# A change to a kernel

A Trainium2 kernel in Tile. Each change is traced through the code before it is run; then its result is given, and at the end why.

## The inputs

From the reference program:

~~~python
D_MODEL = 1024
BATCH = 1
SEQ = 256
DEPTH = 2
N_ATTN_HEADS = 8
ATTN_HEAD_DIM = 64
ATTN_WIDTH = N_ATTN_HEADS * ATTN_HEAD_DIM
MOBA_BLOCK = 256
MOBA_TOPK = 3
Q_CHUNK = 16
CONV_WIDTH = 512
CONV_K = 3
N_BRANCH = 2
SPLIT_SIZES = (ATTN_WIDTH, ATTN_WIDTH, ATTN_WIDTH, CONV_WIDTH, CONV_WIDTH, CONV_WIDTH, D_MODEL, D_MODEL)
IN_COLS = sum(SPLIT_SIZES)
SPLIT_POINTS = tuple(int(s) for s in np.cumsum(SPLIT_SIZES)[:-1])
PEER_HEADS = 8
PEER_NKEYS = 128
PEER_EXPERTS = PEER_NKEYS * PEER_NKEYS
PEER_DKEY = 256
PEER_HALF = PEER_DKEY // 2
PEER_TOPK = 16
PEER_TOK_CHUNK = 128
NORM_EPS = 1e-6
MASK_VALUE = -1e30
kernel_name = "hybrid_moba_shortconv_peer_adaln"
_drawn_inputs = setup_inputs
def setup_inputs(seed: int = 0) -> dict:
    key = jax.random.key(seed)
    ks = jax.random.split(key, 16)
    L, D = DEPTH, D_MODEL
    def nrm(k, shape, s):
        return jax.random.normal(k, shape, jnp.float32) * s
    return {
        "x": nrm(ks[0], (BATCH, SEQ, D), 1.0),
        "c": nrm(ks[1], (BATCH, D), 1.0),
        "norm1_g": 1.0 + nrm(ks[2], (L, D), 0.02),
        "norm2_g": 1.0 + nrm(ks[3], (L, D), 0.02),
        "w_ada": nrm(ks[4], (L, D, 6 * D), 0.5 * D ** -0.5),
        "b_ada": nrm(ks[5], (L, 6 * D), 0.02),
        "w_in": nrm(ks[6], (L, D, IN_COLS), D ** -0.5),
        "conv_w": nrm(ks[7], (L, CONV_K, CONV_WIDTH), CONV_K ** -0.5),
        "w_attn_proj": nrm(ks[8], (L, ATTN_WIDTH, D), ATTN_WIDTH ** -0.5),
        "w_conv_proj": nrm(ks[9], (L, CONV_WIDTH, D), CONV_WIDTH ** -0.5),
        "w_out": nrm(ks[10], (L, D, D), D ** -0.5),
        "w_query": nrm(ks[11], (L, D, PEER_HEADS * PEER_DKEY), D ** -0.5),
        "sub_keys": nrm(ks[12], (L, PEER_HEADS, 2, PEER_NKEYS, PEER_HALF), PEER_HALF ** -0.5),
        "expert_u": nrm(ks[13], (L, PEER_EXPERTS, D), D ** -0.5),
        "expert_v": nrm(ks[14], (L, PEER_EXPERTS, D), PEER_HEADS ** -0.5),
        "final_g": 1.0 + nrm(ks[15], (D,), 0.02),
    }
def setup_inputs(seed=0):
    import zlib
    import numpy as np
    out = dict(_drawn_inputs(seed))
    spreads = {}
    factors = {}
    for name, (base, spread) in spreads.items():
        noise = np.random.default_rng([zlib.crc32(name.encode()), seed]).standard_normal(out[name].shape)
        drawn = base * np.exp(spread * noise) if base else spread * noise
        out[name] = __import__('jax').numpy.asarray(drawn.astype(out[name].dtype))
    for name, factor in factors.items():
        out[name] = (out[name] * factor).astype(out[name].dtype)
    return out
~~~

## The kernel

This version passes the check below. Parts that the changes do not touch are left out, as marked.

~~~python
from collections import deque
from contextlib import ExitStack
import concourse.bass as bass
import concourse.tile as tile
from concourse import mybir
from concourse._compat import with_exitstack
F32 = mybir.dt.float32
F32R = mybir.dt.float32r
BF = mybir.dt.bfloat16
F16 = mybir.dt.float16
U32 = mybir.dt.uint32
AF = mybir.ActivationFunctionType
OP = mybir.AluOpType
AX = mybir.AxisListType
DEPTH, S, D = 2, 256, 1024
NT = S // 128
KD = D // 128
NH, HD = 8, 64
EPS = 1e-6
BIG = 3.0e32
LOW = -3.0e38
TB = 4
NE = 128
NROWS = 7
GROUPS = ("U0", "U1", "V0", "U2", "V1", "U3", "V2", "V3")
AHEAD = 2
NRAW, NRAW0 = 3, 5
NFIRST = (6, 2)
START = "cuuccvcuccvcc"
SPOTS = [int((i + 0.5) * 19 / 16) for i in range(16)]
LAGS = (4, 3, 2, 1, 0)
WAIT = (4, 0)
WARM = (3, 6, 6)
LEAD = 4
POOL_START, POOL_MIX, POOL_PROJ = 0.5, (0.45, 0.3), 0.34
def f(ap):
    return ap.bitcast(F32)
@with_exitstack
def body(ctx: ExitStack, tc: tile.TileContext, d: dict, out: bass.AP):
    nc = tc.nc
    V, A, G, T = nc.vector, nc.scalar, nc.gpsimd, nc.tensor
    cst = ctx.enter_context(tc.tile_pool(name="cst", bufs=1))
    strm = ctx.enter_context(tc.tile_pool(name="strm", bufs=3))
    work = ctx.enter_context(tc.tile_pool(name="work", bufs=1))
    split = {}
    def open_split():
        split["stack"] = ExitStack()
        split["w"] = split["stack"].enter_context(tc.tile_pool(name="split", bufs=1))
    def open_h():
        split["h"] = split["stack"].enter_context(tc.tile_pool(name="hid", bufs=1))
    open_split()
    open_h()
    psum = ctx.enter_context(tc.tile_pool(name="psum", bufs=1, space=bass.MemoryType.PSUM))
    ctx.enter_context(tc.manual_schedule())
    def mm_ps(shape):
        return psum.tile(shape, F32, name="mm", bufs=2)
    def w_ps(shape):
        return psum.tile(shape, F32, name="wp", bufs=2)
    def y_ps(shape):
        return psum.tile(shape, F32, name="yp", bufs=4)
    groups = []
    def pairs(kind, ap, n):
        for u in range(0, n, 2):
            groups.append((kind, [(slice(0, 2), ap[u:u + 2].rearrange("u p c -> p u c"))]))
    def ada_pair(l, r, m):
        a = d["w_adat"]
        return (("col", l, r, m), [(slice(0, 1), a[l, r, m]), (slice(1, 2), a[l, r + 1, m])])
    def ada_rows(l, r, k):
        a = d["w_adag"][l, r].rearrange("(k p) c -> k p c", p=128)
        return (("row", l, r, k), [(slice(0, 2), a[k:k + 2].rearrange("u p c -> p u c"))])
    def weave(main, extra, spots):
        extra = deque(extra)
        res = []
        for i, g in enumerate(main):
            res.append(g)
            if extra and i in spots:
                res.append(extra.popleft())
        assert not extra
        return res
    def take_groups():
        g = list(groups)
        groups.clear()
        return g
    stream = []
    for l in range(DEPTH):
        n = NFIRST[l]
        pairs("qk", d["w_qk"][l, :n], n)
        pairs("v", d["w_v"][l], 4)
        pairs("qk", d["w_qk"][l, n:], 8 - n)
        pairs("conv", d["w_cv"][l], 12)
        pairs("gate", d["w_gt"][l], 16)
        for u in range(4):
            groups.append(("proj", [(slice(0, 1), d["w_ap"][l][u:u + 1].rearrange("u p c -> p u c")),
                                    (slice(1, 2), d["w_cp"][l][u:u + 1].rearrange("u p c -> p u c"))]))
        a = take_groups()
        ex = [ada_rows(l, r, k) for r in range(2) for k in range(0, KD, 2)]
        if l == 0:
            cols = [ada_pair(0, 0, m) for m in range(KD)]
            parts = {"c": cols, "u": a[:n // 2], "v": a[n // 2:n // 2 + 2]}
            a = a[n // 2 + 2:]
            start = [parts[ch].pop(0) for ch in START]
            assert not any(parts.values())
            ex = [ada_pair(0, 2, m) for m in range(KD)] + ex
            a = start + weave(a, ex, SPOTS)
        else:
            ex = [ada_pair(l, 2, m) for m in range(KD)] + ex
            a = weave(a, ex, [4 + int(i * 20 / 16) for i in range(16)])
        stream += a
        pairs("out", d["w_out"][l].rearrange("(k p) c -> k p c", p=128), 8)
        pairs("query", d["w_query"][l], 16)
        stream += take_groups()
        u_ap = d["expert_u"][l]
        v_ap = d["expert_v"][l].rearrange("(i j) c -> j i c", j=128)
        for kind, src in (("U", u_ap), ("V", v_ap)):
            for u in range(0, NE, 2):
                groups.append((kind, [(slice(0, 2), src[u:u + 2].rearrange("u p c -> p u c"))]))
        a = take_groups()
        ex = [ada_pair(l + 1, 0, m) for m in range(KD)] if l + 1 < DEPTH else []
        stream += weave(a, ex, [int((i + 0.5) * NE / len(ex)) for i in range(len(ex))])
    state = {"dma": 0, "unit": 0, "out": 0, "out0": 0, "v": 0}
    raws = {}
    early = ExitStack()
    first = early.enter_context(tc.tile_pool(name="first", bufs=1))
    def load_ahead():
        while state["dma"] < len(stream):
            kind, parts = stream[state["dma"]]
            if state["dma"] < len(START):
                if state["out0"] == NRAW0:
                    return
                t = first.tile([128, 2, D], F32, name="raw0", bufs=NRAW0)
                state["out0"] += 1
            elif state["out"] < NRAW:
                t = strm.tile([128, 2, D], F32, name="raw", bufs=NRAW)
                state["out"] += 1
            else:
                return
            for s, ap in parts:
                nc.sync.dma_start(t[:, s], ap)
            raws[state["dma"]] = t
            state["dma"] += 1
    xt = cst.tile([128, NT, D], F32, name="xt")
    cbc = cst.tile([128, D], F32, name="cbc")
    xh = first.tile([128, KD, S], F32, name="xh")
    crow = xh[:, 0:4].rearrange("p k s -> p (k s)")
    V.memset(crow, 0.0)
    nc.sync.dma_start(crow[0:1], d["c"])
    for t in range(NT):
        nc.sync.dma_start(xt[:, t], d["x"][t * 128:(t + 1) * 128])
    ss = cst.tile([128, 16], F32, name="ss")
    eps = cst.tile([128, 1], F32, name="eps")
    V.memset(eps, EPS)
    A.activation(ss[:, 15:16], eps, AF.Sqrt)
    bcol = cst.tile([128, DEPTH, 4, KD], F32, name="bcol")
    nc.scalar.dma_start(bcol, d["b_ada"])
    ngc = cst.tile([128, DEPTH, 2, KD], F32, name="ngc")
    nc.scalar.dma_start(ngc, d["norm_g"])
    ccol = cst.tile([128, KD], F32, name="ccol")
    nc.scalar.dma_start(ccol, d["c_col"])
    cw = cst.tile([128, DEPTH, 4, 3], F32, name="cw")
    nc.scalar.dma_start(cw, d["conv_w"])
    load_ahead()
    ones = cst.tile([128, 128], F32, name="ones")
    V.memset(ones, 1.0)
    def distances(dist):
        G.iota(dist[:, :128], pattern=[[-1, 128]], base=0, channel_multiplier=1, allow_small_or_imprecise_dtypes=True)
        G.iota(dist[:, 128:], pattern=[[-1, 256]], base=128, channel_multiplier=1, allow_small_or_imprecise_dtypes=True)
    dist = first.tile([128, 384], F32, name="dist")
    distances(dist)
    ident = cst.tile([128, 128], F32, name="ident")
    V.tensor_scalar(ident, dist[:, :128], 0.0, None, op0=OP.is_equal)
    iot = cst.tile([128, 512], BF, name="iot")
    G.iota(iot, pattern=[[1, 512]], base=0, channel_multiplier=0, allow_small_or_imprecise_dtypes=True)
    iotf = cst.tile([128, 128], F32, name="iotf")
    G.iota(iotf, pattern=[[1, 128]], base=0, channel_multiplier=0, allow_small_or_imprecise_dtypes=True)
    io16 = cst.tile([128, 16], BF, name="io16")
# ... lines 176 to 180 left out
    adac = cst.tile([128, DEPTH, 4, KD], F32, name="adac")
    acol = cst.tile([128, DEPTH, 2, KD], F32, name="acol")
    later = []
    def after(n, fn):
        later.append([n, fn])
    def tick():
        due = [x for x in later if x[0] <= 0]
        for x in due:
            later.remove(x)
            x[1]()
        for x in later:
            x[0] -= 1
    acc_of = {}
    def gate_begin(l, r):
        acc = work.tile([128, D], F32, name=f"acc{r}")
        G.memset(acc, 0.0)
        nc.gpsimd.dma_start(acc[0:1], d["b_gate"][l, r:r + 1])
        acc_of[l, r] = acc
    def gate_row(pool, l, r):
        acc = acc_of.pop((l, r))
        g = pool.tile([128, D], F32, name="row")
        for q in range(2):
            ps = w_ps([128, 512])
            T.matmul(ps, ones, acc[:, q * 512:(q + 1) * 512], start=True, stop=True)
            A.activation(g[:, q * 512:(q + 1) * 512], ps, AF.Copy)
        return g
    def ada_unit(kind, o, raw):
        what, l, r, k = kind
        if what == "row":
            acc = acc_of[l, r]
            V.scalar_tensor_tensor(acc, raw, ccol[:, k + o:k + o + 1], acc, op0=OP.mult, op1=OP.add)
            return
        col = adac[:, l, r + o, k:k + 1]
        V.scalar_tensor_tensor(raw, raw, 1.0, cbc, op0=OP.mult, op1=OP.mult, accum_out=col)
# ... lines 215 to 219 left out
    done = set()
    ready = deque()
    more = {"pool": None, "n": 0}
    pol = {"pool": 0.0, "acc": 0.0}
    def l_engine():
        pol["acc"] += pol["pool"]
        if pol["acc"] >= 0.999:
            pol["acc"] -= 1.0
            return G
        return V
    def next_unit():
        i = state["unit"]
        if i >= 2 * len(stream):
            return False
        g, o = divmod(i, 2)
        kind = stream[g][0]
        if kind in ("query", "U", "V"):
            return False
        raw = raws[g][:, o]
        state["unit"] += 1
        if o == 1:
            raws.pop(g)
            state["out0" if g < len(START) else "out"] -= 1
        if isinstance(kind, tuple):
            ada_unit(kind, o, raw)
            load_ahead()
            return True
        state["v"] += kind == "v"
        if g < len(START) and (kind == "qk" or state["v"] == 3):
            h = first.tile([128, D], F32R, name="wh0", bufs=NFIRST[0] + 1)
            lo = first.tile([128, D], F32R, name="wl0", bufs=NFIRST[0] + 1)
        else:
            src = split["w"]
            if more["pool"] is not None:
                src = (split["w"],) * 3 + (more["pool"],) * 2
                src = src[more["n"] % 5]
                more["n"] += 1
            h = src.tile([128, D], F32R, name="wh", bufs=3 if src is split["w"] else 2)
            lo = src.tile([128, D], F32R, name="wl", bufs=3 if src is split["w"] else 2)
        A.activation(h, raw, AF.Copy)
        ready.append((kind, h, lo))
        if o == 1:
            load_ahead()
        l_engine().tensor_tensor(lo, raw, f(h), op=OP.subtract)
        return True
    def dense(kind):
        while isinstance(stream[state["unit"] // 2][0], tuple):
            next_unit()
        g = state["unit"] // 2
        assert stream[g][0] == kind and state["unit"] % 2 == 0
        return raws[g]
    def dense_done():
        raws.pop(state["unit"] // 2)
        state["unit"] += 2
        state["out"] -= 1
        load_ahead()
    bg = deque()
    credit = [0.0]
    def fill(budget):
        credit[0] = min(credit[0] + budget, 3000.0)
        while bg and credit[0] > 0:
            cost = next(bg[0], -1)
            if cost is None:
                return
            if cost < 0:
                bg.popleft()
            else:
                credit[0] -= cost
    def unit(kind):
        n = AHEAD + (2 if more["pool"] is not None and kind != "out" else 0)
        while len(ready) < n + 1 and next_unit():
            pass
        return take(kind)
    def take(kind):
        k, h, lo = ready.popleft()
        assert k == kind, (k, kind)
        return h, lo
    def step(ps, h, lo, mh, ml, k, first, last):
        c = slice(k * 128, (k + 1) * 128)
        T.matmul(ps, h[:, c], mh[:, k], start=first, stop=False)
        T.matmul(ps, h[:, c], ml[:, k], start=False, stop=False)
        T.matmul(ps, lo[:, c], mh[:, k], start=False, stop=last)
    def still(ps, h, lo, mh, ml, nk):
        for k in range(nk):
            step(ps, h, lo, mh, ml, k, k == 0, k == nk - 1)
    def warm_sqrt():
        A.activation(ss[:, 15:16], eps, AF.Sqrt)
    def square(pool, t, q, e=None):
        s = pool.tile([128, 512], BF, name="sq", bufs=2)
        x, a = xt[:, t, q * 512:(q + 1) * 512], ss[:, 2 * t + q:2 * t + q + 1]
        if e is None:
            A.activation(s, x, AF.Square, scale=D ** -0.5, accum_out=a)
        else:
            e.scalar_tensor_tensor(s, x, 1.0 / D, x, op0=OP.mult, op1=OP.mult, accum_out=a)
    def turned(xps, t, q):
        for k in range(4 * q, 4 * q + 4):
            T.transpose(xps[k // 2][:, k % 2, t * 128:(t + 1) * 128], xt[:, t, k * 128:(k + 1) * 128], ident)
    def keep_warm(n):
        if n:
            ps = y_ps([128, 512])
            for _ in range(n):
                T.matmul(ps, iot[:, :128], iot, start=True, stop=True)
    def turned_ps():
        return [mm_ps([128, 2, S]) for _ in range(2)] + [w_ps([128, 2, S]) for _ in range(2)]
    def finish(pool, ys, row, kind, last):
        ws = [unit(kind), take(kind)]
        for t in range(NT):
            for i, (sh, sl) in enumerate(last):
                across(ys, sh, sl, *ws[i], False, i == 1, [t])
            if t:
                while len(ready) < 2 and next_unit():
                    pass
            update(pool, ys, row, t, None, range(NT)[-1])
        return turn_x()
    def update(pool, ys, row, t, xg_fg, last_t, ops=()):
        for q in range(2):
            tmp = pool.tile([128, 512], F32, name="tmp", bufs=2)
            c = slice(q * 512, (q + 1) * 512)
            V.tensor_tensor(tmp, ys[2 * t + q], row[:, c], op=OP.mult)
            for _ in range(2):
                if ops:
                    ops.popleft()()
            V.tensor_tensor(xt[:, t, c], xt[:, t, c], tmp, op=OP.add)
            if ops:
                ops.popleft()()
            square(pool, t, q)
            if xg_fg is not None:
                xg, fg = xg_fg
                e = V if t == last_t and q else G
                e.tensor_tensor(xg[:, t, c], xt[:, t, c], fg[:, c], op=OP.mult)
    def turn_x(order=(0, 1)):
        xps = turned_ps()
        for t in order:
            for q in range(2):
                if t == order[1] and q:
                    keep_warm(WARM[0])
                turned(xps, t, q)
        keep_warm(WARM[1])
        return xps
    def scale(xg, t, y, *engines):
        for q, e in enumerate(engines):
            c = slice(q * 512, (q + 1) * 512)
            if e is A:
                A.activation(xg[:, t, c], xg[:, t, c], AF.Copy, scale=y)
            else:
                e.tensor_scalar(xg[:, t, c], xg[:, t, c], y, None, op0=OP.mult)
        nc.sync.dma_start(out[t * 128:(t + 1) * 128], xg[:, t])
    def rstd_ops(a, b):
        v, y, z = ss[:, 4 + a:4 + b], ss[:, 6 + a:6 + b], ss[:, 8 + a:8 + b]
        return y, deque([
            lambda: V.scalar_tensor_tensor(v, ss[:, 2 * a:2 * b:2], EPS, ss[:, 2 * a + 1:2 * b:2], op0=OP.add, op1=OP.add),
            lambda: A.activation(z, v, AF.Sqrt),
            lambda: V.reciprocal(y, z),
            lambda: V.scalar_tensor_tensor(z, y, -0.5, v, op0=OP.mult, op1=OP.mult),
            lambda: V.tensor_tensor(z, z, y, op=OP.mult),
            lambda: V.scalar_tensor_tensor(y, z, 1.5, y, op0=OP.add, op1=OP.mult)])
    def rstd():
        y, ops = rstd_ops(0, NT)
        for i, op in enumerate(ops):
            op()
            if i == 1:
                while 1 < len(ready) < 3 and next_unit():
                    pass
        return y
    def rms_row(between=lambda: None):
        dg = work.tile([128, NT, 128], F32, name="dg")
        y = rstd()
        for t in range(NT):
            if t:
                A.activation(dg[:, t], ident, AF.Copy, scale=y[:, t:t + 1])
            else:
                V.tensor_scalar(dg[:, t], ident, y[:, t:t + 1], None, op0=OP.mult)
        ps = y_ps([128, S])
        for t in range(NT):
            T.matmul(ps[:, t * 128:(t + 1) * 128], ones, dg[:, t], start=True, stop=True)
        between()
# ... lines 396 to 398 left out
    def first_norm(xps):
        rr = rms_row(lambda: [next_unit() for _ in range(2)])
        for j in range(KD // 2):
            V.tensor_tensor(xh[:, 2 * j:2 * j + 2], xps[j], rr[:, None].to_broadcast([128, 2, S]), op=OP.mult)
        hh = split["h"].tile([128, KD, S], F32R, name="hh")
        hl = split["h"].tile([128, KD, S], F32R, name="hl")
        n = NFIRST[0]
        ws, reach, nv = [], [], 0
        pss = [(y_ps if i < 4 else mm_ps)([128, S]) for i in range(n)]
        vp = [w_ps([128, 512]) for _ in range(NT)]
        k = 0
        def shift(k):
            a, b = acol[:, 0, 0, k:k + 1], adac[:, 0, 0, k:k + 1]
            z = work.tile([128, S], F32, name="hf", bufs=4)
            A.activation(hh[:, k], xh[:, k], AF.Identity, bias=b, scale=a)
            A.activation(z, xh[:, k], AF.Identity, bias=b, scale=a)
            (V if k == KD - 1 else G).tensor_tensor(hl[:, k], z, f(hh[:, k]), op=OP.subtract)
        def products(nu, nk):
            new = [(i, x) for i in range(nu) for x in range(reach[i], nk)]
            for i, x in new:
                h, lo = (w[:, x * 128:(x + 1) * 128] for w in ws[i])
                T.matmul(pss[i], h, hh[:, x], start=(x == 0), stop=False)
                T.matmul(pss[i], lo, hh[:, x], start=False, stop=False)
            for i, x in new:
                h = ws[i][0][:, x * 128:(x + 1) * 128]
                T.matmul(pss[i], h, hl[:, x], start=False, stop=(x == KD - 1))
                reach[i] = x + 1
# ... lines 426 to 449 left out
    def v_unit(vp, hh, hl, h, lo, u):
        for kk in range(2):
            k = 2 * u + kk
            for t in range(NT):
                ts = slice(t * 128, (t + 1) * 128)
                c = slice(kk * 512, (kk + 1) * 512)
                T.matmul(vp[t], hh[:, k, ts], h[:, c], start=(k == 0), stop=False)
                T.matmul(vp[t], hh[:, k, ts], lo[:, c], start=False, stop=False)
                T.matmul(vp[t], hl[:, k, ts], h[:, c], start=False, stop=(k == KD - 1))
    def norm(l, w, kind, xps):
        rr = rms_row()
        keep_warm(WARM[2])
        hh = split["h"].tile([128, KD, S], F32R, name="hh")
        hl = split["h"].tile([128, KD, S], F32R, name="hl")
        ws, pss = [], []
        def products(k, low):
            if not ws:
                while len(ready) < 2:
# ... lines 468 to 477 left out
        def shift(k):
            z = work.tile([128, S], F32, name="hf", bufs=4)
            V.scalar_tensor_tensor(z, xps[k // 2][:, k % 2], acol[:, l, w, k:k + 1], rr, op0=OP.mult, op1=OP.mult)
            b = adac[:, l, 2 * w, k:k + 1]
            if k == 0:
                V.tensor_scalar(hh[:, k], z, b, None, op0=OP.add)
            else:
                A.activation(hh[:, k], z, AF.Identity, bias=b)
                if k % 2:
                    A.activation(z, z, AF.Identity, bias=b)
            return z, b
# ... lines 489 to 502 left out
    def norm_full(l, xps, hf):
        rr = rms_row()
        keep_warm(WARM[2])
        raw = dense("query")
        pss = [y_ps([128, S]) for _ in range(2)]
        for k in range(KD):
            z = work.tile([128, S], F32, name="hf", bufs=4)
            V.scalar_tensor_tensor(z, xps[k // 2][:, k % 2], acol[:, l, 1, k:k + 1], rr, op0=OP.mult, op1=OP.mult)
            A.activation(hf[:, k], z, AF.Identity, bias=adac[:, l, 2, k:k + 1])
            for x in range(2):
                T.matmul(pss[x], raw[:, x, k * 128:(k + 1) * 128], hf[:, k], start=(k == 0), stop=(k == KD - 1))
        dense_done()
        return pss
    def mixer(pool, l, hh, hl, pss, vp=None):
        more["pool"], more["n"] = pool, 0
        qT = pool.tile([128, 4, S], F32, name="qT")
        kT = pool.tile([128, 4, S], F32, name="kT")
        def qk_done(b, ps):
            if b % 2:
                A.activation(kT[:, b // 2], ps, AF.Copy)
            else:
                A.activation(qT[:, b // 2], ps, AF.Copy, scale=HD ** -0.5)
# ... lines 525 to 527 left out
        dist = pool.tile([128, 384], F32, name="dist")
# ... lines 529 to 533 left out
        yah = pool.tile([128, 4, S], F32R, name="yah")
        yal = pool.tile([128, 4, S], F32R, name="yal")
        P, PT, PV = {}, {}, {}
        both = ((0, slice(0, 128)), (1, slice(128, 384)))
        def scores(n):
            b, o = divmod(n, 2)
            r = slice(o * 64, o * 64 + 64)
            ps = y_ps([128, 384])
            T.matmul(ps[:, :128], qT[r, b, :128], kT[r, b, :128], start=True, stop=True)
            T.matmul(ps[:, 128:], qT[r, b, 128:], kT[r, b], start=True, stop=True)
            p = pool.tile([128, 384], F32, name="p", bufs=5)
            st = pool.tile([128, 6], F32, name="st", bufs=5)
            P[n] = (p, st)
            V.scalar_tensor_tensor(p, dist, -2.0 ** -(n + 1), ps, op0=OP.mult, op1=OP.add)
            for t, c in both:
                V.tensor_reduce(st[:, t:t + 1], p[:, c], axis=AX.X, op=OP.max, negate=True)
        def exps(n):
            p, st = P[n]
            for t, c in both:
                A.activation(p[:, c], p[:, c], AF.Exp, bias=st[:, t:t + 1], accum_out=st[:, 2 + t:3 + t])
            V.reciprocal(st[:, 4:6], st[:, 2:4])
        def share(n):
            p, st = P[n]
            for t, c in both:
                A.activation(p[:, c], p[:, c], AF.Copy, scale=st[:, 4 + t:5 + t])
        def turn(n):
            ps = y_ps([128, 384])
            for i in range(3):
                T.transpose(ps[:, i * 128:(i + 1) * 128], P[n][0][:, i * 128:(i + 1) * 128], ident)
            PT[n] = pool.tile([128, 384], F32, name="pt", bufs=2)
            A.activation(PT[n], ps, AF.Copy)
            P.pop(n)
        def values(n):
            b, o = divmod(n, 2)
            if o == 0:
                PV[b] = y_ps([128, S])
            ps = PV[b][o * 64:o * 64 + 64]
            c = slice(n * 64, n * 64 + 64)
            T.matmul(ps, vt[:, 0, c], PT[n][:, :256], start=True, stop=False)
            T.matmul(ps[:, 128:], vt[:, 1, c], PT[n][:, 256:], start=False, stop=True)
            PT.pop(n)
            if o == 1:
                A.activation(yah[:, b], PV[b], AF.Copy)
                V.tensor_tensor(yal[:, b], PV[b], f(yah[:, b]), op=OP.subtract)
        steps = iter(range(-WAIT[l], 40))
        def attend():
            i = next(steps)
            for lag, fn in zip(LAGS, (values, turn, share, exps, scores)):
                if 0 <= i - lag < NH:
                    fn(i - lag)
        vt = pool.tile([128, NT, 512], F32, name="vt")
# ... lines 585 to 598 left out
        ych = pool.tile([128, 4, S], F32R, name="ych")
        ycl = pool.tile([128, 4, S], F32R, name="ycl")
        zt = pool.tile([128, 4, S + 2], F32, name="zt")
        V.memset(zt[:, :, 0:2], 0.0)
        bt, ct = None, None
        for i in range(12):
# ... lines 605 to 609 left out
            if kind == 0:
                bt = pool.tile([128, S], F32, name="bt", bufs=2)
                A.activation(bt, ps, AF.Copy)
            elif kind == 1:
                ct = pool.tile([128, S], F32, name="ct", bufs=1)
                A.activation(ct, ps, AF.Copy)
            else:
                V.tensor_tensor(zt[:, b, 2:], ps, ct, op=OP.mult)
                yc = pool.tile([128, S], F32, name="yc", bufs=2)
# ... lines 619 to 622 left out
                def parts(b=b, yc=yc):
                    A.activation(ych[:, b], yc, AF.Copy)
                    V.tensor_tensor(ycl[:, b], yc, f(ych[:, b]), op=OP.subtract)
                after(1, parts)
            tick()
        gt = pool.tile([128, 16, S], F32, name="gt")
# ... lines 629 to 636 left out
        mh = pool.tile([128, KD, S], F32R, name="mh")
        ml = pool.tile([128, KD, S], F32R, name="ml")
        for u in range(4):
            pr = []
            for yh, yl in ((yah, yal), (ych, ycl)):
                h, lo = unit("proj")
                ps = mm_ps([128, 2, S]) if yh is yah else w_ps([128, 2, S])
                for m in range(2):
                    still(ps[:, m], h[:, m * 512:(m + 1) * 512], lo[:, m * 512:(m + 1) * 512], yh, yl, 4)
# ... lines 646 to 655 left out
        load_keys(l, 4)
        row = None
        ys = [y_ps([128, 512]) for _ in range(4)]
        for k in range(KD - 2):
            h, lo = unit("out")
            if k == 4:
                row = gate_row(pool, l, 0)
                warm_sqrt()
            across(ys, mh[:, k], ml[:, k], h, lo, k == 0, False)
            tick()
        pol["pool"] = 1.0
        more["pool"] = None
        return finish(pool, ys, row, "out", [(mh[:, k], ml[:, k]) for k in (KD - 2, KD - 1)])
    def across(ys, sh, sl, h, lo, first, last, ts=range(NT)):
        for t in ts:
            ts = slice(t * 128, (t + 1) * 128)
            for q in range(2):
                c = slice(q * 512, (q + 1) * 512)
                T.matmul(ys[2 * t + q], sh[:, ts], h[:, c], start=first, stop=False)
                T.matmul(ys[2 * t + q], sh[:, ts], lo[:, c], start=False, stop=False)
                T.matmul(ys[2 * t + q], sl[:, ts], h[:, c], start=False, stop=last)
    def route(pool, t, q, s4, sel, l, idx):
        tv = pool.tile([128, 4, 16], F32, name="tv", bufs=2)
        ti = pool.tile([128, 4, 16], U32, name="ti", bufs=2)
# ... lines 680 to 687 left out
        tf = pool.tile([128, 4, 16], BF, name="tf", bufs=2)
# ... lines 689 to 694 left out
        bv = pool.tile([128, 2, 16], F32, name="bv", bufs=2)
        bp = pool.tile([128, 2, 16], U32, name="bp", bufs=2)
# ... lines 697 to 708 left out
        pos = pool.tile([128, 2, 32], U32, name="pos", bufs=2)
# ... lines 710 to 712 left out
        posf = pool.tile([128, 2, 32], BF, name="posf", bufs=2)
# ... lines 714 to 716 left out
        for x in range(2):
            oh = pool.tile([128, 2, 16, 16], BF, name="oh")
# ... lines 719 to 724 left out
        if idx is not None:
            e = pool.tile([128, 32], F32, name="ei", bufs=2)
            V.tensor_scalar(e, sel[:, 0, cols], 128.0, float(l * 128 * NE), op0=OP.mult, op1=OP.add)
            V.tensor_tensor(e, e, sel[:, 1, cols], op=OP.add)
            V.tensor_copy(idx[:, cols], e)
            yield 400
    def shares(pool, sel, heads):
        n = heads.stop - heads.start
        g = sel[:, 2, 16 * heads.start:16 * heads.stop].rearrange("p (n k) -> p n k", n=n)
        sm = pool.tile([128, 8], F32, name="sm", bufs=2)
        V.tensor_reduce(sm[:, :n], g, axis=AX.X, op=OP.add)
        V.reciprocal(sm[:, :n], sm[:, :n])
        V.tensor_tensor(g, g, sm[:, :n, None].to_broadcast([128, n, 16]), op=OP.mult)
    def factors(sel, iT, jT, gT):
        for i, o in enumerate((iT, jT, gT)):
            ps = w_ps([128, 128])
            T.transpose(ps, sel[:, i], ident)
            if i:
                V.tensor_copy(o, ps)
            else:
                V.tensor_scalar(o, ps, -1.0, None, op0=OP.mult)
    keys = deque()
    def load_keys(l, n):
        keys.append(work.tile([128, 4, 128], F32, name="sk", bufs=2))
        nc.scalar.dma_start(keys[-1], d["sub_keys"][l][:, n:n + 4])
    def query(l, hf, pss, pool, got, step):
        pend = None
        banks = {}
        def score(n, qs):
            if n % 4 == 0:
                for t in range(NT):
                    banks[t] = w_ps([128, 4, 128])
                banks["k"] = keys.popleft()
            for t in range(NT):
                T.matmul(banks[t][:, n % 4], qs[:, t * 128:(t + 1) * 128], banks["k"][:, n % 4],
                         start=True, stop=True)
            if n % 4 == 3:
                for t in (1, 0):
                    s4 = pool.tile([128, 4, 128], F32, name=f"sc{t}", bufs=4 - 2 * t)
                    A.activation(s4, banks[t], AF.Copy)
                    got(t, n // 4, s4)
        for n in range(16):
            if n < 2:
                ps = pss[n]
            else:
                raw = dense("query")
                ps = mm_ps([128, S])
                for k in range(KD):
                    T.matmul(ps, raw[:, n % 2, k * 128:(k + 1) * 128], hf[:, k], start=(k == 0), stop=(k == KD - 1))
                if n % 2:
                    dense_done()
            qs = pool.tile([128, S], F32, name="qs", bufs=2)
            A.activation(qs, ps, AF.Copy)
            if pend:
                score(*pend)
            pend = (n, qs)
            if n in (6, 10):
                load_keys(l, n + 2)
            tick()
            step(n)
        score(*pend)
    def experts(es, xp, l, hf, pss):
        sel = [xp.tile([128, 3, 128], F32, name=f"sel{t}") for t in range(NT)]
        idx = xp.tile([128, 128], U32, name="idx")
        av = xp.tile([128, 128], F32, name="av")
        cv = xp.tile([128, 128], F32, name="cv")
        y1 = xp.tile([128, D], F32, name="y1")
        h1 = xp.tile([128, D], F32, name="h1")
        iT = xp.tile([128, 128], F32, name="iT")
        jT = xp.tile([128, 128], F32, name="jT")
        gT = xp.tile([128, 128], F32, name="gT")
        rp = es.enter_context(tc.tile_pool(name="route", bufs=1, side="right"))
        rows = {"U": d["expert_rows"].rearrange("l e c -> (l e) c"), "V": d["expert_v"].rearrange("l e c -> (l e) c")}
        for q in range(2):
            ps = y_ps([128, 512])
            for k in range(4):
                T.transpose(ps[:, k * 128:(k + 1) * 128], hf[:, 4 * q + k, 128:], ident)
            A.activation(h1[:, q * 512:(q + 1) * 512], ps, AF.Copy)
        tasks = deque((g[0], int(g[1]), s) for g in GROUPS for s in range(32))
        flying = deque()
        routed = set()
        ready_c = set()
        ys = []
        seen = {"dve": False}
        def issue():
            while tasks and len(flying) < NROWS and tasks[0][1] in routed:
                kind, q, s = tasks.popleft()
                t = xp.tile([128, D], F32, name="rows", bufs=NROWS)
                s += 32 * q
                G.indirect_dma_start(out=t, out_offset=None, in_=rows[kind],
                                     in_offset=bass.IndirectOffsetOnAxis(ap=idx[:, s:s + 1], axis=0))
                flying.append((kind, q, s, t))
        def weights(q):
            if q not in ready_c:
                ready_c.add(q)
                c = slice(32 * q, 32 * q + 32)
                shares(rp, sel[1], slice(2 * q, 2 * q + 2))
                V.tensor_tensor(cv[:, c], cv[:, c], sel[1][:, 2, c], op=OP.mult)
        def use():
            if not flying:
                return
            kind, q, s, t = flying.popleft()
            if kind == "U":
                V.scalar_tensor_tensor(t, t, 1.0, h1, op0=OP.mult, op1=OP.mult, accum_out=av[:, s:s + 1])
                if s % 32 == 31:
                    c = slice(32 * q, 32 * q + 32)
                    after(6, lambda: A.activation(cv[:, c], av[:, c], AF.Gelu_apprx_tanh))
                    after(9, lambda: weights(q))
            else:
                assert q in ready_c
                if seen["dve"]:
                    V.scalar_tensor_tensor(y1, t, cv[:, s:s + 1], y1, op0=OP.mult, op1=OP.add)
                else:
                    V.tensor_scalar(y1, t, cv[:, s:s + 1], None, op0=OP.mult)
                    seen["dve"] = True
            issue()
        scores = {}
        def route_all():
            for t in (1, 0):
                for q in range(4):
                    while (t, q) not in scores:
                        yield None
                    yield from route(rp, t, q, scores.pop((t, q)), sel[t], l, idx if t else None)
                    if t:
                        routed.add(q)
            for _ in range(3):
                yield None
            shares(rp, sel[0], slice(0, 8))
            yield 600
            factors(sel[0], iT, jT, gT)
            yield 1500
        def got(t, q, s4):
            scores[t, q] = s4
        def step(n):
            fill(2600)
            issue()
            if n >= 9:
                use()
        bg.append(route_all())
        query(l, hf, pss, rp, got, step)
        issue()
        hs = ExitStack()
        hot = hs.enter_context(tc.tile_pool(name="hot", bufs=1))
        ah = es.enter_context(tc.tile_pool(name="acth", bufs=1, side="right")).tile([128, 64, 128], F32, name="ah")
        low = ExitStack()
        al = low.enter_context(tc.tile_pool(name="actl", bufs=1, side="right")).tile([128, 64, 128], F32, name="al")
        halves = (al, ah)
        def onehots(half, b):
            p = hot.tile([128, TB, 128], F32, name="hp", bufs=3)
            q = hot.tile([128, TB, 64], F32, name="hq", bufs=3)
            for i in range(TB):
                t = b * TB + i
                A.activation(p[:, i], iotf, AF.Abs, bias=iT[:, t:t + 1])
                V.tensor_scalar(q[:, i], iotf[:, 64 * half:64 * half + 64], jT[:, t:t + 1], gT[:, t:t + 1],
                                op0=OP.is_equal, op1=OP.mult)
            A.activation(p, p, AF.Relu, bias=1.0, scale=-1.0)
            return p, q
        def weigh(half):
            on = deque()
            nb = 128 // TB
            for b in range(nb + 1):
                if b < nb:
                    on.append(onehots(half, b))
                if b:
                    p, q = on.popleft()
                    ps = w_ps([128, TB, 64])
                    for t in range(TB):
                        T.matmul(ps[:, t], p[:, t], q[:, t], start=True, stop=True)
                    a = halves[half][:, :, (b - 1) * TB:b * TB]
                    V.tensor_tensor(a, a, ps.rearrange("p t j -> p j t"), op=OP.mult)
                yield
        weighing = weigh(0)
        done, begun = [0], [0]
        for e in range(0, NE, 4):
            ps = mm_ps([128, 4, 128])
            for u in range(0, 4, 2):
                raw = dense("U")
                for x in range(2):
                    for k in range(KD):
                        T.matmul(ps[:, u + x], raw[:, x, k * 128:(k + 1) * 128], hf[:, k, :128],
                                 start=(k == 0), stop=(k == KD - 1))
                    if bg:
                        fill(1350)
                    elif e >= 64:
                        i = e + u + x
                        while done[0] < 33 and done[0] * (NE - begun[0]) < 34 * (i + 1 - begun[0]):
                            next(weighing, None)
                            done[0] += 1
                    if bg or e < 64:
                        begun[0] = e + u + x + 1
                    use()
                    tick()
                dense_done()
            A.activation(halves[e // 64][:, e % 64:e % 64 + 4], ps, AF.Gelu_apprx_tanh)
        for _ in weighing:
            pass
        weighing = weigh(1)
        ys.extend(y_ps([128, 512]) for _ in range(2))
        ys.extend(y1[:, q * 512:(q + 1) * 512] for q in range(2))
        row = fg = None
        left = len(tasks) + len(flying)
        for e in range(0, NE, 2):
            if e == 64:
                for _ in weighing:
                    pass
                low.close()
                hs.close()
                if l + 1 < DEPTH:
                    open_split()
                tail = es.enter_context(tc.tile_pool(name="tail", bufs=1))
                if l + 1 == DEPTH:
                    fg = tail.tile([128, D], F32, name="fg")
                    nc.scalar.dma_start(fg, bass.AP(tensor=d["final_g"].tensor, offset=d["final_g"].offset,
                                                    ap=[[0, 128], [1, D]]))
            if e == 112:
                row = gate_row(tail, l, 1)
            if e == 122:
                assert not flying and not tasks
                warm_sqrt()
                xg = None
                if fg is not None:
                    xg = tail.tile([128, NT, D], F32, name="xg"), fg
                update(tail, ys, row, 1, xg, 0)
                if xg:
                    z, ops = rstd_ops(1, 2)
                    for op in ops:
                        op()
                    scale(xg[0], 1, z, V, A)
            raw = dense("V")
            for x in range(2):
                i = e + x
                for q in range(2):
                    T.matmul(ys[q], halves[i // 64][:, i % 64], raw[:, x, q * 512:(q + 1) * 512],
                             start=(i == 0), stop=(i == NE - 1))
                if x:
                    next(weighing, None)
                while len(tasks) + len(flying) > left * (1 - (i + 1) / 118):
                    if not flying:
                        break
                    use()
                tick()
            dense_done()
        if xg:
            y, ops = rstd_ops(0, 1)
            update(tail, ys, row, 0, xg, 0)
            for op in ops:
                op()
            scale(xg[0], 0, y, V, A)
            es.close()
            return None
        pol["pool"] = 1.0
        while len(ready) < 2 and next_unit():
            pass
        update(tail, ys, row, 0, None, 0)
        xps = turn_x((1, 0))
        es.close()
        return xps
    for t in range(NT):
        for q in range(2):
            square(first, t, q)
    xps = turned_ps()
    for t in range(NT):
        for q in range(2):
            turned(xps, t, q)
    pol["pool"] = POOL_START
    for l in range(DEPTH):
        if l:
            open_h()
        h = norm(l, 0, "qk", xps) if l else first_norm(xps)
        gate_begin(l, 0)
        gate_begin(l, 1)
        early.close()
        pol["pool"] = POOL_MIX[l]
        with ExitStack() as es:
            xps = mixer(es.enter_context(tc.tile_pool(name="mix", bufs=1)), l, *h)
        es = ExitStack()
        xp = es.enter_context(tc.tile_pool(name="exp", bufs=1, side="right"))
        hf = xp.tile([128, KD, S], F32, name="hfull")
        split["stack"].close()
        xps = experts(es, xp, l, hf, norm_full(l, xps, hf))
def lay_out(i):
    import numpy as np
    def c(a):
        return np.ascontiguousarray(a)
    L = DEPTH
    w = np.asarray(i["w_in"])
    ada = np.asarray(i["w_ada"]).reshape(L, D, 6, D)
    ab = np.asarray(i["b_ada"]).reshape(L, 6, D)
    def blocks(a, n):
        return a.reshape(L, KD, 128, n, 128).transpose(0, 3, 2, 1, 4).reshape(L, n, 128, D)
    def proj(a):
        a = np.asarray(a).reshape(L, 4, 128, 4, 2, 128).transpose(0, 3, 2, 4, 1, 5)
        return a.reshape(L, 4, 128, D)
    r = {
        "x": np.asarray(i["x"]).reshape(S, D),
        "c": np.asarray(i["c"]),
        "c_col": np.asarray(i["c"]).reshape(KD, 128).T,
        "norm_g": np.stack([np.asarray(i["norm1_g"]), np.asarray(i["norm2_g"])], 1).reshape(L, 2, KD, 128).transpose(3, 0, 1, 2),
        "w_adat": ada[:, :, [0, 1, 3, 4]].reshape(L, D, 4, KD, 128).transpose(0, 2, 3, 4, 1),
        "w_adag": ada[:, :, [2, 5]].transpose(0, 2, 1, 3),
        "b_ada": ab[:, [0, 1, 3, 4]].reshape(L, 4, KD, 128).transpose(3, 0, 1, 2),
        "b_gate": ab[:, [2, 5]],
        "w_qk": blocks(w[:, :, :1024], 8).reshape(L, 2, 4, 128, D).transpose(0, 2, 1, 3, 4).reshape(L, 8, 128, D),
        "w_v": w[:, :, 1024:1536].reshape(L, 4, 2, 128, 512).transpose(0, 1, 3, 2, 4).reshape(L, 4, 128, D),
        "w_cv": w[:, :, 1536:3072].reshape(L, KD, 128, 3, 4, 128).transpose(0, 4, 3, 2, 1, 5).reshape(L, 12, 128, D),
        "w_gt": blocks(w[:, :, 3072:], 16),
        "conv_w": np.asarray(i["conv_w"]).reshape(L, 3, 4, 128).transpose(3, 0, 2, 1),
        "w_ap": proj(i["w_attn_proj"]),
        "w_cp": proj(i["w_conv_proj"]),
        "w_out": np.asarray(i["w_out"]),
        "w_query": blocks(np.asarray(i["w_query"]), 16),
        "sub_keys": np.asarray(i["sub_keys"]).reshape(L, 16, 128, 128).transpose(0, 3, 1, 2),
        "expert_u": np.asarray(i["expert_u"]).reshape(L, 128, 128, KD, 128).transpose(0, 2, 4, 3, 1).reshape(L, 128, 128, D),
        "expert_v": np.asarray(i["expert_v"]),
        "expert_rows": np.asarray(i["expert_u"]),
        "final_g": np.asarray(i["final_g"]).reshape(1, D),
    }
    return {k: c(a) for k, a in r.items()}
def build(arrays):
    import concourse.bacc as bacc
    nc = bacc.Bacc("TRN2", target_bir_lowering=False, num_devices=1)
    d = {}
    for k, a in arrays.items():
        d[k] = nc.dram_tensor(f"in_{k}_dram", a.shape, mybir.dt.from_np(a.dtype), kind="ExternalInput").ap()
    o = nc.dram_tensor("out_0_dram", (S, D), F32, kind="ExternalOutput").ap()
    with tile.TileContext(nc) as tc:
        body(tc, d, o)
    return nc
def kernel(**inputs):
    from concourse.bass_utils import run_bass_kernel_spmd as run
    arrays = lay_out(inputs)
    nc = build(arrays)
    r = run(nc, [{f"in_{k}_dram": a for k, a in arrays.items()}], core_ids=[0])
    return r.results[0]["out_0_dram"].reshape(1, S, D)
~~~

## The check

Each version is built for the chip and then run in the instruction-level simulator with its race detector on. The run must end, and the outputs must be finite and agree with the reference within bounds. A version can fail by a data race, a semaphore race, a deadlock, NaN or inf, wrong values, a read of memory that it has not written, or a refusal by the build. The simulator fills memory that was never written with NaN and refuses most reads of bytes that still belong to an earlier tile. Tile gives a tile its slot at its first write; tiles of one tag take their slots in the order in which the code first writes them, while other ready work may be reordered; a deadlock over slots is found when the kernel is built.

## Change 1, to the kernel above

~~~diff
--- before.py
+++ after.py
@@ -21,18 +21,18 @@
 LOW = -3.0e38
 TB = 4
 NE = 128
+LAST = 10
 NROWS = 7
 GROUPS = ("U0", "U1", "V0", "U2", "V1", "U3", "V2", "V3")
 AHEAD = 2
 NRAW, NRAW0 = 3, 5
 NFIRST = (6, 2)
 START = "cuuccvcuccvcc"
-SPOTS = [int((i + 0.5) * 19 / 16) for i in range(16)]
 LAGS = (4, 3, 2, 1, 0)
 WAIT = (4, 0)
 WARM = (3, 6, 6)
 LEAD = 4
-POOL_START, POOL_MIX, POOL_PROJ = 0.5, (0.45, 0.3), 0.34
+POOL_START, POOL_MIX, POOL_PROJ = 0.5, (0.6, 0.4), 0.34
 def f(ap):
     return ap.bitcast(F32)
 @with_exitstack
@@ -68,12 +68,12 @@
     def ada_rows(l, r, k):
         a = d["w_adag"][l, r].rearrange("(k p) c -> k p c", p=128)
         return (("row", l, r, k), [(slice(0, 2), a[k:k + 2].rearrange("u p c -> p u c"))])
-    def weave(main, extra, spots):
+    def weave(main, extra, first=0):
         extra = deque(extra)
-        res = []
+        res, n, m = [], len(extra), len(main) - first
         for i, g in enumerate(main):
             res.append(g)
-            if extra and i in spots:
+            while extra and (n - len(extra)) * m < (i + 1 - first) * n:
                 res.append(extra.popleft())
         assert not extra
         return res
@@ -101,12 +101,17 @@
             start = [parts[ch].pop(0) for ch in START]
             assert not any(parts.values())
             ex = [ada_pair(0, 2, m) for m in range(KD)] + ex
-            a = start + weave(a, ex, SPOTS)
         else:
             ex = [ada_pair(l, 2, m) for m in range(KD)] + ex
-            a = weave(a, ex, [4 + int(i * 20 / 16) for i in range(16)])
+        pairs("out", d["w_out"][l].rearrange("(k p) c -> k p c", p=128), 8)
+        a += take_groups()
+        if l + 1 < DEPTH:
+            ex += [ada_pair(l + 1, 0, m) for m in range(KD)]
+        if l == 0:
+            a = start + weave(a, ex)
+        else:
+            a = weave(a, ex, 4)
         stream += a
-        pairs("out", d["w_out"][l].rearrange("(k p) c -> k p c", p=128), 8)
         pairs("query", d["w_query"][l], 16)
         stream += take_groups()
         u_ap = d["expert_u"][l]
@@ -114,11 +119,23 @@
         for kind, src in (("U", u_ap), ("V", v_ap)):
             for u in range(0, NE, 2):
                 groups.append((kind, [(slice(0, 2), src[u:u + 2].rearrange("u p c -> p u c"))]))
-        a = take_groups()
-        ex = [ada_pair(l + 1, 0, m) for m in range(KD)] if l + 1 < DEPTH else []
-        stream += weave(a, ex, [int((i + 0.5) * NE / len(ex)) for i in range(len(ex))])
+        stream += take_groups()
     state = {"dma": 0, "unit": 0, "out": 0, "out0": 0, "v": 0}
     raws = {}
+    place = {}
+    for i, g in enumerate(stream):
+        if g[0] == "U":
+            place[i] = place.get(i - 1, -1) + 1
+        elif g[0] == "query":
+            place[i] = -1
+    spare = {}
+    spare_of = {}
+    def spare_part(i):
+        for b in sorted(spare):
+            if i in place and place[i] <= 8 * b + 1:
+                spare_of[i] = b, spare[b]
+                return spare.pop(b)
+        return None
     early = ExitStack()
     first = early.enter_context(tc.tile_pool(name="first", bufs=1))
     def load_ahead():
@@ -129,6 +146,8 @@
                     return
                 t = first.tile([128, 2, D], F32, name="raw0", bufs=NRAW0)
                 state["out0"] += 1
+            elif (t := spare_part(state["dma"])) is not None:
+                pass
             elif state["out"] < NRAW:
                 t = strm.tile([128, 2, D], F32, name="raw", bufs=NRAW)
                 state["out"] += 1
@@ -269,9 +288,14 @@
         assert stream[g][0] == kind and state["unit"] % 2 == 0
         return raws[g]
     def dense_done():
-        raws.pop(state["unit"] // 2)
+        g = state["unit"] // 2
+        raws.pop(g)
         state["unit"] += 2
-        state["out"] -= 1
+        if g in spare_of:
+            b, t = spare_of.pop(g)
+            spare[b] = t
+        else:
+            state["out"] -= 1
         load_ahead()
     bg = deque()
     credit = [0.0]
@@ -783,7 +807,7 @@
             tick()
             step(n)
         score(*pend)
-    def experts(es, xp, l, hf, pss):
+    def experts(es, xp, rp, low, halves, l, hf, pss):
         sel = [xp.tile([128, 3, 128], F32, name=f"sel{t}") for t in range(NT)]
         idx = xp.tile([128, 128], U32, name="idx")
         av = xp.tile([128, 128], F32, name="av")
@@ -793,7 +817,6 @@
         iT = xp.tile([128, 128], F32, name="iT")
         jT = xp.tile([128, 128], F32, name="jT")
         gT = xp.tile([128, 128], F32, name="gT")
-        rp = es.enter_context(tc.tile_pool(name="route", bufs=1, side="right"))
         rows = {"U": d["expert_rows"].rearrange("l e c -> (l e) c"), "V": d["expert_v"].rearrange("l e c -> (l e) c")}
         for q in range(2):
             ps = y_ps([128, 512])
@@ -865,10 +888,6 @@
         issue()
         hs = ExitStack()
         hot = hs.enter_context(tc.tile_pool(name="hot", bufs=1))
-        ah = es.enter_context(tc.tile_pool(name="acth", bufs=1, side="right")).tile([128, 64, 128], F32, name="ah")
-        low = ExitStack()
-        al = low.enter_context(tc.tile_pool(name="actl", bufs=1, side="right")).tile([128, 64, 128], F32, name="al")
-        halves = (al, ah)
         def onehots(half, b):
             p = hot.tile([128, TB, 128], F32, name="hp", bufs=3)
             q = hot.tile([128, TB, 64], F32, name="hq", bufs=3)
@@ -939,17 +958,7 @@
             if e == 112:
                 row = gate_row(tail, l, 1)
             if e == 122:
-                assert not flying and not tasks
                 warm_sqrt()
-                xg = None
-                if fg is not None:
-                    xg = tail.tile([128, NT, D], F32, name="xg"), fg
-                update(tail, ys, row, 1, xg, 0)
-                if xg:
-                    z, ops = rstd_ops(1, 2)
-                    for op in ops:
-                        op()
-                    scale(xg[0], 1, z, V, A)
             raw = dense("V")
             for x in range(2):
                 i = e + x
@@ -958,25 +967,29 @@
                              start=(i == 0), stop=(i == NE - 1))
                 if x:
                     next(weighing, None)
-                while len(tasks) + len(flying) > left * (1 - (i + 1) / 118):
+                while len(tasks) + len(flying) > LAST + (left - LAST) * (1 - (i + 1) / NE):
                     if not flying:
                         break
                     use()
                 tick()
             dense_done()
-        if xg:
-            y, ops = rstd_ops(0, 1)
-            update(tail, ys, row, 0, xg, 0)
-            for op in ops:
-                op()
-            scale(xg[0], 0, y, V, A)
-            es.close()
-            return None
+        xg = None
+        if fg is not None:
+            xg = tail.tile([128, NT, D], F32, name="xg"), fg
         pol["pool"] = 1.0
-        while len(ready) < 2 and next_unit():
-            pass
-        update(tail, ys, row, 0, None, 0)
-        xps = turn_x((1, 0))
+        for t in range(NT):
+            while t and flying:
+                use()
+            update(tail, ys, row, t, xg, 1)
+            if xg:
+                y, ops = rstd_ops(t, t + 1)
+                for op in ops:
+                    op()
+                scale(xg[0], t, y, V, A)
+            elif t == 0:
+                while len(ready) < 2 and next_unit():
+                    pass
+        xps = None if xg else turn_x()
         es.close()
         return xps
     for t in range(NT):
@@ -1001,7 +1014,16 @@
         xp = es.enter_context(tc.tile_pool(name="exp", bufs=1, side="right"))
         hf = xp.tile([128, KD, S], F32, name="hfull")
         split["stack"].close()
-        xps = experts(es, xp, l, hf, norm_full(l, xps, hf))
+        rp = es.enter_context(tc.tile_pool(name="route", bufs=1, side="right"))
+        low = ExitStack()
+        halves = [stack.enter_context(tc.tile_pool(name=f"act{n}", bufs=1, side="right", reuse_waits="tile"))
+                  .tile([128, 64, 128], F32, name=f"a{n}") for n, stack in (("h", es), ("l", low))][::-1]
+        for b in range(8):
+            part = halves[b // 4][:, b % 4 * 16:b % 4 * 16 + 16].rearrange("p j t -> p (j t)")
+            spare[b] = part.rearrange("p (u c) -> p u c", u=2)
+        load_ahead()
+        pss = norm_full(l, xps, hf)
+        xps = experts(es, xp, rp, low, halves, l, hf, pss)
 def lay_out(i):
     import numpy as np
     def c(a):
~~~

### Trace

1. The diff in order.
- Constants: `LAST = 10` is added, `SPOTS` goes, and `POOL_MIX` rises.
- `weave` spreads extras by ratio, with a `first` offset.
- The stream puts the `out` groups inside the woven part. The layer l+1 column pairs move there from the U/V part.
- `place`, `spare`, `spare_of` and `spare_part` are new. `load_ahead` tries a spare part before a `raw` slot (3 slots, 8 KiB each).
- `dense_done` returns a spare part instead of lowering `state["out"]`.
- `experts` receives `rp`, `low` and `halves`. The pools `route`, `acth` and `actl` now open before `norm_full`.
- The V loop drains gathered rows down to 10, and the tail runs t = 0, then t = 1.
- The layer loop fills `spare[0..7]` with 8 KiB views of the two 32 KiB half tiles.

2. Weave, layer 0. The main list is 1 qk + 6 conv + 8 gate + 4 proj + 4 out = 23 groups; extras are 8 + 8 + 8 = 24. At i=0 the test `0*23 < 24` holds, then `23 < 24` pops a second; a third fails at `46 < 24`. At i=22 the bound is 23*24, so all are popped and the assert holds. A column pair may follow the last `out`; `dense` runs `next_unit` while the kind is a tuple, so it is consumed.

3. Weave, layer 1. Main is 3 + 2 + 1 + 6... the qk count needs correcting: `NFIRST[1]` = 2 gives 1 qk group, then 2 v and 3 qk, so main is 6 + 6 + 8 + 4 + 4 = 28. Extras are 16 and m is 24. At i=27 the bound is 24*16, so the list empties. Row groups for r=0 are extras 8 to 11 and come before the `out` groups, ahead of `gate_row` at k=4.

4. Do layer 1's columns arrive early enough? They are written in layer 0's mixer into `adac[:, 1, 0:2]`, a separate l index, and read in layer 1's `norm`. The tail of `ada_unit` is left out; the printed write is disjoint from layer 0's.

5. Spare views inside layer 0. Part b holds columns 16b to 16b+15. The GELU for `e` = 16b runs after U groups 8b and 8b+1 have been consumed. `place[i] <= 8 * b + 1` admits only those groups and earlier. For b=0 the last permitted group is 1, read by matmuls before the activation at e=0. For b=3 it is 25, read before e=48. For b=7 it is 57, before e=112. `place` starts at 0 for the first U because the preceding query has -1. The shape [128, 16, 128] becomes [128, 2, 1024], matching `t[:, s]`. Weighing of half 0 starts only at e >= 64, after every load into it. Layer 0's reuse is sound.

6. Tail. At i=127 the bound is `LAST + 0` = 10 rows; at most `NROWS` = 7 fly and 3 remain as tasks. `update` for t=0 reads only `ys[0]` and `ys[1]`. Then `while t and flying: use()` drains, and each `use` calls `issue`, so all tasks are finished before `ys[2]`, `ys[3]` (views of `y1`) are read. U3's weights become due 9 ticks after its last row, with V2's 32 rows still ahead of V3. The tail order is legal.

7. What remains in `spare` when layer 0 ends? Each use pops a part, and `dense_done` puts it back with `spare[b] = t`. All 64 U groups are consumed, so every part returns: eight entries. No printed line clears the dictionary. Four of them view layer 0's `al`, closed by `low.close()` at e=64 of the V loop; four view `ah`, closed by `es.close()`.

8. Can anything take one before layer 1 refills it? V groups are absent from `place`, so `i in place` refuses them, and so are layer 1's mixer groups. The query groups are in `place` with value -1. Layer 1's mixer consumes its `out` units through `next_unit`, which calls `load_ahead` at o == 1. With up to three groups loaded ahead, `state["dma"]` reaches the first query group while `out` groups are still waiting. There `spare_part` is asked first: sorted b=0, `-1 <= 1`, so it returns the layer 0 view. The next seven succeed too. All 8 query groups (16 units) are sent to tiles of closed pools. The refill stands after the mixer and comes too late.

9. After the refill. `spare[0..7]` now hold views of the new half tiles, and `load_ahead` sends U groups 0, 1, ... into them; these are the first writes of the new tiles. `spare_of` still carries the old views for the queries. When query group 0 ends, `spare[0]` becomes the old view; U groups later take old views again, for instance through b=1 with `place` 8 or 9. So layer 0's `al` and `ah` are written and read deep inside layer 1.

10. What does this do to allocation? A tile's release depends on all its accessors. The right-side stack of layer 1 (exp, route, acth, actl) has the same sizes as layer 0's, so the new halves need the old halves' bytes. Their first write, the DMA of U group 0 on `nc.sync`, must follow the old tiles' release. That release must follow the matmuls reading the old views, including those of later U groups, whose DMAs stand behind group 0's on the same sync queue. Each side waits for the other. Layer 1's mixer pool may meet the same block earlier where its bytes overlap the old halves, since the query DMAs come late in the mixer.

11. If release were instead fixed at pool closing, the stale DMAs would be refused or would overwrite live mixer bytes, which also fails, under another letter. The Trainium skill does not say how a write after release is handled.

12. Weighing. The stream order, the in-layer spare limits and the tail hold. The fault is certain on every schedule: stale `spare` entries survive layer 0, and layer 1's query loads take them. With releases tied to all accessors, the expected first symptom is a slot cycle found at build. A refused or corrupted access to released bytes is the alternative.

Verdict before the run: it deadlocks (chance of passing: 5 in 100).

### Result

The version deadlocked.

~~~text
DeadlockException: Deadlock detected!
Tile raw_7057 (needed by I-7058, InstDMACopy from kernel.py::157) is waiting for a slot of tag 'raw' (without tag= or offset=, a tile's tag is its name) of pool 'strm' (bufs=3); all of that tag's slots are held by raw_7011, raw_7027, raw_7038.
If the tiles on a line above must be live at the same time, raise bufs= for their tag or give some of them another tag.
  line 1078, in kernel: nc = build(arrays)
  line 1072, in build: with tile.TileContext(nc) as tc:
~~~

## Trying a fix

Steps 7, 8 and 10 found it. The layer 1 groups in raw_7011, raw_7027 and raw_7038 (bufs=3) stall because `wh` likely needs old `al` bytes, kept by stale query views; I-7058 loads the fourth into raw_7057. Emptying `spare` at `low.close()` stops this before layer 1's queries.

~~~diff
--- before.py
+++ after.py
@@ -947,4 +947,5 @@
                 for _ in weighing:
                     pass
+                spare.clear()
                 low.close()
                 hs.close()
~~~

All 64 U groups are consumed by then, so the eight returned parts go and `spare_of` is empty. Layer 1's first queries use `raw` until the refill supplies new views, as in layer 0. No space is added. The risk is a second fault in layer 1 or in the reordered tail, hidden behind the build stop; layer 0's identical path makes this less likely. Chance of passing: 84 in 100.

The patched version passed the check.

The pass confirms that the stale entries caused the stop; the patched version was not run on a chip. It cures the fault and gives up nothing of the lending within a layer. Emptying `spare` in the layer loop before `mixer` should also serve, untested. `row` of `tail`, which the same engine writes before `wh`, may be the tile that waits instead. "layer 0's identical path" is too strong: only layer 1 takes the `xg` branch.

## Why change 1 failed

A tile's release depends on all its accessors, even those that reach it through a view kept after its pool closed. `dense_done` keeps such views with `spare[b] = t`, and the query groups' `place` of -1 meets `spare_part`'s condition for every part. Those query loads are issued on `nc.sync` after I-7058, so the old tiles cannot be released while it waits. Before the change `load_ahead` filled only `raw0` and `raw` tiles, whose pools stay open while loads into them are in use.

On a chip. The build stops while the instructions are being ordered, so no program exists and nothing reaches a chip.

The trace in hindsight. The forecast was right. Steps 7 and 8 decided it.

Step 3, "At i=27 the bound is 24*16, so the list empties": it empties at i=26, since 15*24 < 23*16.

Step 9, "U groups 0, 1, ... into them": after the last `out` unit, U0 to U2 would hold the three `raw` slots, and U3 to U9 would take new parts 1 to 7. Its "b=1 with `place` 8 or 9" fails too, as the first old view would go to U10, through b=2.

Step 10's "the DMA of U group 0" as first write falls with it, being U3's. The stop comes earlier than that cycle: the waiting load is the fourth group of layer 1, asked for in layer 0's tail. Step 10's aside on an earlier block is therefore nearer, but the tile that blocks there is likely `wh` of the reopened `split` pool or `row` of `tail`, both ahead of the mixer pool. The result settles step 11's doubt.

To carry over. When a change lends views of tiles through a store that outlives their pools, check that the stale views are gone before any later load, here those of the next layer's query groups, can take one.
